# A change to a kernel

A Trainium2 kernel in raw Bass. Each change is traced through the code before it is run; then its result is given, and at the end why.

## The inputs

From the reference program:

~~~python
D_MODEL = 1024
BATCH = 1
SEQ = 512
DEPTH = 1
D_MIX = D_MODEL
D_ATTN = D_MIX // 2
D_LRU = D_MIX - D_ATTN
HEAD_DIM = 64
N_ATTN_HEADS = D_ATTN // HEAD_DIM
N_LRU_BLOCKS = 8
LRU_BLOCK = D_LRU // N_LRU_BLOCKS
CONV_WIDTH = 4
LRU_C = 8.0
Q_BLOCK = 128
N_GROUPS = 4
EXPERTS_PER_GROUP = 4
N_EXPERTS = N_GROUPS * EXPERTS_PER_GROUP
TOP_K_IN_GROUP = 2
D_EXPERT = D_MODEL // 2
LN_EPS = 1e-5
RMS_EPS = 1e-6
NEG_INF = -1e30
DEEPNORM_ALPHA = (2.0 * DEPTH) ** 0.25
DEEPNORM_BETA = (8.0 * DEPTH) ** -0.25
D_IN = 3 * D_ATTN + N_ATTN_HEADS + 2 * D_LRU
_first_inputs = first_inputs
_narrow_inputs = first_inputs
GRID_W = 64
CTX_LEN = 256
NA_HEADS = 8
NA_WIN_R = 8
NA_WIN_C = 16
GQA_HEADS = 8
GQA_KV_HEADS = 2
ROPE_THETA = 10000.0
N_EXPERTS_2 = 32
TOP_K = 4
D_FF = D_MODEL
SWIGLU_LIMIT = 7.0
SWIGLU_ALPHA = 1.702
EXPERT_BLOCK = 128
NORM_EPS = 1e-6
NA_WIDTH = NA_HEADS * HEAD_DIM
GQA_WIDTH = GQA_HEADS * HEAD_DIM
GQA_KV_WIDTH = GQA_KV_HEADS * HEAD_DIM
def setup_inputs(seed=0):
    out = dict(first_inputs(seed))
    for name, value in second_inputs(seed + 1).items():
        if name != "x":
            out[name + "_2"] = value
    return out
def setup_inputs(seed=0):
    import zlib
    import numpy as np
    out = dict(_drawn_inputs(seed))
    spreads = {}
    factors = {'ctx_2': 6.953,
     'c_ctx_2': 2.818,
     'b_mod_2': 8.0,
     'g_pre_mix_2': 8.0,
     'g_post_mix_2': 8.0,
     'g_pre_ffn_2': 8.0,
     'g_post_ffn_2': 28.038,
     'rpb_2': 51.382,
     'g_qnorm_2': 8.0,
     'g_knorm_2': 8.0,
     'b_router_2': 47.466,
     'b_gu_2': 43.319,
     'b_dn_2': 64.0}
    for name, (base, spread) in spreads.items():
        noise = np.random.default_rng([zlib.crc32(name.encode()), seed]).standard_normal(out[name].shape)
        drawn = base * np.exp(spread * noise) if base else spread * noise
        out[name] = __import__('jax').numpy.asarray(drawn.astype(out[name].dtype))
    for name, factor in factors.items():
        out[name] = (out[name] * factor).astype(out[name].dtype)
    return out
~~~

## The kernel

This version passes the check below. Parts that the changes do not touch are left out, as marked.

~~~python
from collections import namedtuple
from contextlib import ExitStack, contextmanager
import concourse.bass as bass
from concourse import mybir
F32 = mybir.dt.float32
F32R = mybir.dt.float32r
I32 = mybir.dt.int32
U32 = mybir.dt.uint32
ALU = mybir.AluOpType
ACT = mybir.ActivationFunctionType
AX = mybir.AxisListType
P = 128
D = 1024
KD = D // P
T = 512
TT = T // P
CTX = 256
TC = CTX // P
HD = 64
NH = 8
DA = 512
# ... lines 22 to 24 left out
HI_SLOTS = 3
# ... lines 26 to 45 left out
    before = nc.snapshot_sems()
# ... lines 47 to 62 left out
    s.after, s.offset, s.ahead, s.ahead_landed = after, offset, 0, ()
    s.raw = pieces([k.ring[:, i, :] for i in range(slots)], split)
    s.lo = pieces([k.ring_lo[:, i, :] for i in range(slots)], split)
    s.hi = pieces([k.hi_ring[:, i, :] for i in range(HI_SLOTS)] + list(more_hi), split)
# ... lines 67 to 74 left out
    dst = s.raw[c % slots]
    if len(src.shape) == 3:
        dst = dst.rearrange("p (a b) -> p a b", a=src.shape[1])
# ... lines 78 to 113 left out
def chunk_halves(pe, k, s, c, width, per=0, j=0):
    pe.wait_ge(s.lo_made, per * j + c + 1)
    hi = s.hi[c % len(s.hi)].rearrange("p (a b) -> p a b", b=width)
    lo = s.lo[c % len(s.lo)].rearrange("p (a b) -> p a b", b=width)
    return hi, lo
NBIAS = 6 * KD
COLUMNS = {}
def column_rows(a):
    rows = [("conv_w", a["conv_w"].rearrange("o w (j p) -> (o w j) p", p=P)),
            ("conv_b", a["conv_b"].rearrange("o (j p) -> (o j) p", p=P)),
            ("b_rg", a["b_rg"].rearrange("o (j p) -> (o j) p", p=P)),
            ("b_ig", a["b_ig"].rearrange("o (j p) -> (o j) p", p=P)),
            ("lam", a["lru_lambda"].rearrange("o (j p) -> (o j) p", p=P)),
            ("g_lru", a["g_lru"].rearrange("o (j p) -> (o j) p", p=P)),
# ... lines 128 to 133 left out
    at = 0
# ... lines 135 to 139 left out
    at = COLUMNS[name][0] + j
# ... lines 141 to 144 left out
class Modulation:
# ... lines 146 to 158 left out
    def load(self, pool, c):
        slot, n = self.place[c], self.use(c)
        if n:
            pool.wait_ge(self.s.acc, [b for b in range(c) if self.place[b] == slot][-1] + 1)
        _, w, _, piece = self.jobs[c // KD][0:4]
# ... lines 164 to 179 left out
    def sum(self, k, pe, jobs):
        for i in jobs:
            pe.wait_ge(self.s.acc, KD * (i + 1))
            if i >= 2:
                pe.wait_ge(self.s.reduced, i - 1)
            for kd in range(KD):
                bank = k.psum[:, self.pairs[i % 2] + kd // 4, P * (kd % 4):P * (kd % 4) + P]
                ins = pe.transpose(bank, self.acc[i % NACC][:, kd * P:(kd + 1) * P], k.ident[:])
            ins.then_inc(self.s.summed, 1)
    def put(self, k, dve, jobs):
        for i in jobs:
# ... lines 191 to 193 left out
            pair = k.psum[:, self.pairs[i % 2]:self.pairs[i % 2] + 2, :].rearrange("p b (m n) -> p (b m) n", n=P)
# ... lines 195 to 221 left out
def first_in(nc, k, a, xn, u, chunks, whole, ada, acc, later, held):
    rows, nrows = column_rows(a)
    outs = [(n, use, i) for n, ch in enumerate(chunks) for use in ch["uses"]
            for i in range(TT if use["kind"] == "T" else 2)]
    after = [sum(o[0] <= n for o in outs) for n in range(len(chunks))]
    at = k.small
# ... lines 228 to 234 left out
    turned, bias_turned = k.psum[:, 0, 0:nrows], k.psum[:, 1, 0:2 * NBIAS]
    direct = [k.psum[:, i, 0:KD] for i in range(2)]
    zeros = k.arena[0:1, ZEROS_AT:ZEROS_AT + RPB_PAD]
    PAIRS, TURN = (2, 4), (6, 7, 2, 3, 4, 5, 6, 7)
    with stage(nc) as ctx:
        s = sems(nc, ctx, "in1", "loaded", "made", "cols_turned", "copied", "sig", "done", "silu", "zero", "padded", "ready",
# ... lines 241 to 280 left out
        def _(pool):
            link = chain(pool, s.done)
            link(pool.memset(k.ident[:], 0.0))
            pool.affine_select(out=k.ident[:], in_=k.ident[:], compare_op=ALU.not_equal, fill=1.0, base=0,
                               pattern=[[-1, P]], channel_multiplier=1).then_inc(s.made, 1)
# ... lines 286 to 305 left out
            for c in range(len(mod.place)):
                if c == mod.early:
                    pool.wait_ge(s.turned, KD)
                mod.load(pool, c)
        @block.tensor
        def _(pe):
# ... lines 312 to 325 left out
            def turn_x(i):
                for t in range(TT):
                    ins = pe.transpose(k.psum[:, TURN[i], t * P:(t + 1) * P], xn[:, t, i * P:(i + 1) * P], k.ident[:])
                ins.then_inc(s.turned, 1)
            pe.wait_ge(s.loaded, 16 * (len(rows) + 2))
            pe.wait_ge(s.made, 1)
# ... lines 332 to 345 left out
            for kk in range(KD):
                if kk < 2:
                    pe.wait_ge(s.whole, kk + 1)
# ... lines 349 to 380 left out
        def _(act):
# ... lines 382 to 386 left out
            act.activation(k.silu[:], k.cols[:, COLUMNS["c1"][0]:COLUMNS["c1"][0] + 3 * KD], ACT.Sigmoid).then_inc(s.sig, 1)
# ... lines 388 to 393 left out
            for i in range(KD):
                act.wait_ge(s.turned, i + 1)
                if i >= 2:
                    act.wait_ge(s.u_lo, i - 1)
                act.activation(whole[i % 2], k.psum[:, TURN[i], :], ACT.Identity, bias=k.mod["sh1"][:, i:i + 1],
                               scale=k.mod["sc1"][:, i:i + 1]).then_inc(s.whole, 1)
                act.wait_ge(s.whole, i + 1)
                act.activation(u[0][:, i, :], whole[i % 2], ACT.Copy).then_inc(s.u_hi, 1)
# ... lines 402 to 415 left out
        def _(dve):
# ... lines 417 to 437 left out
            def put(i, name, extra):
                pair = k.psum[:, PAIRS[i]:PAIRS[i] + 2, :].rearrange("p b (m n) -> p (b m) n", n=P)
                dve.wait_ge(s.summed, i + 1)
                dve.tensor_reduce(total[i], pair, AX.X, ALU.add).then_inc(s.reduced, 1)
# ... lines 442 to 457 left out
            dve.tensor_copy(k.cols[:], turned).then_inc(s.copied, 1)
# ... lines 459 to 466 left out
            for t in range(TT):
                dve.tensor_scalar(xn[:, t, :], k.x[:, t, :], aggr[:, t, 0:1], rstd[:, t:t + 1],
                                  ALU.subtract, ALU.mult).then_inc(s.normed, 1)
# ... lines 470 to 479 left out
            for i in range(KD):
                dve.wait_ge(s.u_hi, i + 1)
                dve.tensor_tensor(u[1][:, i, :], whole[i % 2], u[0][:, i, :].bitcast(F32), ALU.subtract).then_inc(s.u_lo, 1)
# ... lines 483 to 494 left out
def normalise(nc, k, name, src, ntt, width, dst, centre, eps, gain=None, bias=None, store=None, gate=None):
    halves = width // 512
    with stage(nc) as ctx:
        s = sems(nc, ctx, name, "rows", "chain", "ready", "root", "done", "stored")
        at = k.small
# ... lines 500 to 584 left out
def gates_and_lru(nc, k, a, u, z, rest, small, cumulate, xb, gb, xc, r, ig, gl, out, fixed, mod_rows, mod):
# ... lines 586 to 588 left out
    with stage(nc) as ctx:
# ... lines 590 to 600 left out
        e, y, y2, log, turned = (small[:, 32 * i:32 * i + 32] for i in range(5))
# ... lines 602 to 606 left out
        def slot(n):
# ... lines 608 to 611 left out
        def _(pool):
# ... lines 613 to 627 left out
            pool.memset(fixed.parts[64:P].bitcast(F32), 0.0).then_inc(s.fixed, 1)
# ... lines 629 to 633 left out
        def _(sp):
# ... lines 635 to 642 left out
            def load_mod(n):
# ... lines 644 to 646 left out
                sp.dma_start(k.ring[:, slot(n), :], a["w_mod_2"][0, kd * P:(kd + 1) * P, c * CHUNK:(c + 1) * CHUNK]
                             ).then_inc(mod_landed[slot(n)], 16)
# ... lines 649 to 657 left out
        def _(dve):
            link = chain(dve, s.chain)
            def convolve(pair):
                for tap in (2, 1, 0):
                    for j in (2 * pair, 2 * pair + 1):
                        if tap == 2:
                            dve.wait_ge(s.taps, j + 1)
                        else:
                            dve.wait_ge(s.conv, 6 * pair + 2 * (2 - tap) + j % 2 - 1)
# ... lines 667 to 679 left out
            dve.wait_ge(s.turned, 1)
            link(dve.tensor_reduce(by_tile(turned), k.psum[:, 7, :].rearrange("p (t g m) -> p t m g", t=TT, g=GROUPS)[:, :, 0:NH, :],
                                   AX.X, ALU.add))
            dve.scalar_tensor_tensor(out=e, in0=turned, scalar=-1.0, in1=turned, op0=ALU.mult, op1=ALU.max).then_inc(s.absolute, 1)
# ... lines 684 to 688 left out
            for group in range(3):
                dve.tensor_tensor(padded[:, :, 32 * group:32 * group + NH], by_tile(turned), by_tile(log),
                                  ALU.subtract).then_inc(s.logged, 1)
# ... lines 692 to 705 left out
            dve.tensor_tensor(rest, summed, fixed.parts[0:NF].bitcast(F32), ALU.subtract).then_inc(s.part_rest, 1)
# ... lines 707 to 713 left out
        def _(pe):
            def modulate(n):
                c, kd = mod_chunks[n]
                if n >= 2:
                    pe.wait_ge(mod_landed[slot(n)], 16 * ((n - 2) // MOD_SLOTS + 1))
# ... lines 719 to 749 left out
            ins.then_inc(s.turned, 1)
# ... lines 751 to 761 left out
        def _(act):
# ... lines 763 to 795 left out
            act.activation(fixed.parts[0:NF], summed, ACT.Copy).then_inc(s.part_hi, 1)
# ... lines 797 to 800 left out
            act.activation(fixed.parts[32:32 + NH], rest[32:32 + NH], ACT.Copy).then_inc(s.part_hi, 1)
# ... lines 802 to 804 left out
            for b in range(CHUNK // 512):
                act.activation(mod_rows[32 * b:32 * b + 2, 0:512], k.psum[32 * b:32 * b + 2, 4, :], ACT.Copy)
            act.wait_ge(s.mod_used, len(mod_chunks))
            for b in (0, 1):
                act.activation(mod_rows[32 * b:32 * b + 2, 512:1024], k.psum[32 * b:32 * b + 2, 5, :], ACT.Copy)
def attend(nc, k, name, spec, probs, turned, make, first=(), ahead=()):
# ... lines 811 to 820 stand in the diff
        return (u - 4) // 2, (u - 4) % 2
    def leaving(u):
        return (u - 8) // TILES if u >= 8 and u % TILES == 0 and u < NU + 5 else None
    at, m = {}, len(first)
    for u in range(STEPS):
        if 2 <= u <= NU + 1:
            for i in range(len(parts(u - 2))):
                at["p", u - 2, i] = m
                m += 1
        for i in range(len(spec.late.get(u, ()))):
            at["l", u, i] = m
            m += 1
    needed = {}
    for u, groups in spec.late.items():
        for i, group in enumerate(groups):
            needed[group["by"]] = max(needed.get(group["by"], 0), at["l", u, i] + 1)
    logits = k.psum[:, 0:4, :].rearrange("p (b a) n -> p b (a n)", b=2)
    with stage(nc) as ctx:
        s = sems(nc, ctx, name, "scored", "biased", "max_ready", "exp_done", "inverted", "scaled", "turned", "rounded",
                 "split", "mixed", "out_hi", "out_lo")
        hooks = make(nc, ctx)
        neg_max, total, inverse = k.small[:, 0:2], k.small[:, 8:12], k.small[:, 16:20]
        block = ctx.enter_context(nc.Block())
        load_ahead(nc, k, block, name, ahead)
# ... lines 845 to 848 left out
        def bank(m, n):
            return k.psum[:, 4 + m % 2, 0:n]
        @block.gpsimd
        def _(pool):
            hooks.pool(pool)
        @block.tensor
        def _(pe):
            def fill(m, srcs):
                if m >= 2:
                    pe.wait_ge(s.split, m - 1)
                for i, src in enumerate(srcs):
                    ins = pe.transpose(k.psum[:, 4 + m % 2, i * P:(i + 1) * P], src, k.ident[:])
                ins.then_inc(s.turned, 1)
            def score(u):
                h, t = u // TILES, u % TILES
                if t == 0:
                    hooks.queries_ready(pe, h)
                if u in needed:
                    pe.wait_ge(s.split, needed[u])
                if u == 0 and first:
                    pe.wait_ge(s.split, len(first))
                if u >= 2:
                    pe.wait_ge(s.exp_done, u - 1)
                for cols, lhs, rhs, start, stop in spec.products(h, t):
                    ins = pe.matmul(logits[:, u % 2, cols], lhs, rhs, start=start, stop=stop)
                ins.then_inc(s.scored, 1)
            def turn_probs(u):
                pe.wait_ge(s.scaled, u + 1)
                for i, (g0, g1) in enumerate(parts(u)):
                    fill(at["p", u, i], [probs[u % 3][:, g * P:(g + 1) * P] for g in range(g0, g1)])
            def mix(pair, half):
                h = pair // 2
                last = 2 * pair + 1
                if half == 0:
                    pe.wait_ge(s.split, at["p", last, len(parts(last)) - 1] + 1)
                    if pair == 0:
                        hooks.values_ready(pe)
                    if pair % 2 == 0 and h >= 2:
                        pe.wait_ge(s.out_hi, h - 1)
                        if spec.splits:
                            pe.wait_ge(s.out_lo, h - 1)
                entries = spec.mix(h, pair % 2)
                middle = (len(entries) + 1) // 2
# ... lines 892 to 897 stand in the diff
                    ins = pe.matmul(dst, v_lo, p_hi, start=False, stop=n == len(entries) - 1)
                ins.then_inc(s.mixed, 1)
            for m, group in enumerate(first):
                fill(m, group["src"])
            for u in range(STEPS):
                if u < NU:
                    score(u)
                if 2 <= u <= NU + 1:
# ... lines 906 to 908 left out
                for i, group in enumerate(spec.late.get(u, ())):
                    fill(at["l", u, i], group["src"])
        @block.scalar
        def _(act):
            def rounded(m, dst, src):
                act.wait_ge(s.turned, m + 1)
                act.activation(dst, src, ACT.Copy).then_inc(s.rounded, 1)
            def exp(u):
                act.wait_ge(s.max_ready, u + 1)
                if u >= 3:
                    act.wait_ge(s.turned, at["p", u - 3, len(parts(u - 3)) - 1] + 1)
                if u >= 4:
                    act.wait_ge(s.inverted, u - 3)
                n = spec.n(u % TILES)
# ... lines 923 to 925 left out
            for m, group in enumerate(first):
                rounded(m, group["hi"], bank(m, group["hi"].shape[-1]))
            for u in range(STEPS):
                if 2 <= u <= NU + 1:
                    v = u - 2
                    if v >= 4 and v % 2 == 0:
# ... lines 932 to 938 stand in the diff
                for i, group in enumerate(spec.late.get(u, ())):
                    if group["after"]:
                        act.wait_ge(s.scored, group["after"])
                    rounded(at["l", u, i], group["hi"], bank(at["l", u, i], group["hi"].shape[-1]))
                hooks.act_step(act, u, s)
                if leaving(u) is not None:
                    h = leaving(u)
                    act.wait_ge(s.mixed, 4 * h + 4)
                    dst, rows = spec.out(h)[0], spec.out(h)[2]
                    act.activation(dst, k.psum[rows, 6 + h % 2, :], ACT.Copy).then_inc(s.out_hi, 1)
        @block.vector
        def _(dve):
            def rest(m, dst, src, half):
                dve.wait_ge(s.rounded, m + 1)
                dve.tensor_tensor(dst, src, half.bitcast(F32), ALU.subtract).then_inc(s.split, 1)
            def find_max(u):
                h, t = u // TILES, u % TILES
                dve.wait_ge(s.scored, u + 1)
                if spec.bias is not None:
                    part, bias = spec.bias(logits[:, u % 2, :], h, t)
# ... lines 959 to 969 left out
            def scale(u):
                part = probs[u % 3][:, 0:spec.n(u % TILES)]
# ... lines 972 to 974 left out
            for m, group in enumerate(first):
                rows = group["rows"]
                rest(m, group["lo"], k.psum[rows, 4 + m % 2, 0:group["lo"].shape[-1]], group["hi"][rows])
            for u in range(STEPS):
                if u < NU:
                    find_max(u)
                if 1 <= u <= NU:
                    invert(u - 1)
                    scale(u - 1)
                if 2 <= u <= NU + 1:
# ... lines 985 to 990 stand in the diff
                    m, rows = at["l", u, i], group["rows"]
                    rest(m, group["lo"], k.psum[rows, 4 + m % 2, 0:group["lo"].shape[-1]], group["hi"][rows])
                hooks.dve_step(dve, u, s)
                if spec.splits and leaving(u - 1) is not None:
                    h = leaving(u - 1)
                    out_hi, out_lo, rows = spec.out(h)
                    dve.wait_ge(s.out_hi, h + 1)
                    dve.tensor_tensor(out_lo, k.psum[rows, 6 + h % 2, :], out_hi.bitcast(F32), ALU.subtract).then_inc(s.out_lo, 1)
def forgetting_attention(nc, k, a, q, kf, v, o, fixed, mod_rows, bias_rows, following, raw):
    keys = k.ring_lo[:, 0:2, :].rearrange("p a n -> p (a n)").rearrange("p (s j n) -> p s j n", s=2, j=4)
    k_hi, k_lo = keys[:, 0], keys[:, 1]
    values = k.ring_lo[:, 2:4, :].rearrange("p a n -> p (a n)").rearrange("p (s b n) -> p s b n", s=2, b=TT)
    v_hi, v_lo = values[:, 0], values[:, 1]
    padded = fixed.padded
    probs, turned = probabilities(k)
# ... lines 1006 to 1011 stand in the diff
        q_hi, q_lo = padded[:, h % 2, 0, t * P:n], padded[:, h % 2, 1, t * P:n]
        key_hi, key_lo = k_hi[:, h // 2, 0:n], k_lo[:, h // 2, 0:n]
        return [(cols, fixed.neg[:, h, :], fixed.parts[:, 0:n], True, False), (cols, q_hi, key_hi, False, False),
                (cols, q_lo, key_hi, False, False), (cols, q_hi, key_lo, False, False),
                (last, fixed.ident, fixed.causal, False, True)]
    def mix(h, pair):
        cols = slice(P * (h // 2), P * (h // 2) + P)
        return [(v_hi[:, b, cols], v_lo[:, b, cols], b, int(b > 2 * pair), 2) for b in range(2 * pair + 2)]
    def out(h):
        rows = slice(HD * (h % 2), HD * (h % 2) + HD)
        return o[rows, h // 2, :], None, rows
    spec.products, spec.mix, spec.out = products, mix, out
    def make(nc, ctx):
        s = sems(nc, ctx, "fap", "k_hi", "k_lo", "v_hi", "v_lo", "q_hi", "q_lo", "rows_loaded", "gain_loaded", "row",
                 "rows_made", "rows_stored", "w_landed")
        hooks = Parts()
        def halves(h, which):
            rows = slice(HD * (h % 2), HD * (h % 2) + HD)
            return padded[rows, h % 2, which, :], q[rows, h // 2, :]
# ... lines 1031 to 1074 left out
        def q_lo(dve, h):
            dve.wait_ge(s.q_hi, h + 1)
            dst, src = halves(h, 1)
            dve.tensor_tensor(dst, src, halves(h, 0)[0].bitcast(F32), ALU.subtract).then_inc(s.q_lo, 1)
        def key_hi(act, j):
            act.activation(k_hi[:, j, :], kf[:, j, :], ACT.Copy).then_inc(s.k_hi, 1)
        def key_lo(dve, j):
            dve.wait_ge(s.k_hi, j + 1)
            dve.tensor_tensor(k_lo[:, j, :], kf[:, j, :], k_hi[:, j, :].bitcast(F32), ALU.subtract).then_inc(s.k_lo, 1)
        def value_hi(act, i):
            act.activation(v_hi[:, 2 * i:2 * i + 2, :], v[:, 2 * i:2 * i + 2, :], ACT.Copy).then_inc(s.v_hi, 1)
        def value_lo(dve, i):
            dve.wait_ge(s.v_hi, i + 1)
            dve.tensor_tensor(v_lo[:, 2 * i:2 * i + 2, :], v[:, 2 * i:2 * i + 2, :],
                              v_hi[:, 2 * i:2 * i + 2, :].bitcast(F32), ALU.subtract).then_inc(s.v_lo, 1)
# ... lines 1090 to 1118 left out
        hooks.values_ready = lambda pe: pe.wait_ge(s.v_lo, 2)
        return hooks
    attend(nc, k, "fa", spec, probs, turned, make)
def block_one_mixer(nc, k, a):
# ... lines 1123 to 1131 left out
    arena = k.arena
# ... lines 1133 to 1136 left out
    def area(first, n, cols, dtype=F32):
# ... lines 1138 to 1144 left out
    def put_f(dst, j0, offset=0, scale=1.0):
# ... lines 1146 to 1167 left out
    fixed.parts, fixed.third = tail[:, 1024:1024 + T], k.hi_ring[:, 0, 1024:1024 + T]
# ... lines 1169 to 1177 left out
    halves = [k.hi_ring[:, i, :].rearrange("p (j n) -> p j n", n=T) for i in range(3)] + [area(12288, 4, T, F32R)]
# ... lines 1179 to 1181 left out
    branches.whole = [x[:, j, :] for x in (o, lru) for j in range(4)]
    branches.gain = [col(k, name, j) for name in ("g_attn", "g_lru") for j in range(4)]
    branches.parts = (lru, o)
# ... lines 1185 to 1189 left out
    rows = [k.rows[:, 0, :]] + [k.ring[:, 4 + i // 2, D * (i % 2):D * (i % 2) + D] for i in range(4)]
# ... lines 1191 to 1193 left out
def wide(ap, axis, n):
    ap = ap.unsqueeze(axis)
    shape = list(ap.shape)
    shape[axis] = n
    return ap.broadcast_to(shape)
# ... lines 1199 to 1204 left out
def project_and_normalise(nc, k, name, first, mixed, weights, tmp, upper, lower, last, rows, routers, xn, u):
    W = sum(ws.shape[1] for ws, _ in routers)
    router, bias = router_weights(k, W), router_bias(k, W)
    at = k.small
# ... lines 1209 to 1212 left out
    hi, lo, raw = weights
    two = lambda t: x_rows(k.psum[:, 2 * (t % 2):2 * (t % 2) + 2, :])
    x_rows = lambda ap: ap.rearrange("p a n -> p (a n)")
    with stage(nc) as ctx:
        s = sems(nc, ctx, name, "rows", "router", "last", "w_hi", "w_lo", "multiplied", "emptied", "chain", "squared1", "inverted1",
# ... lines 1218 to 1221 left out
        def _(sp):
            if first:
                sp.dma_start(k.pair[0:4 * KD, 0, 0:P], first.columns[1]).then_inc(s.columns, 16)
            if last is not None:
                sp.dma_start(raw[3].rearrange("p (a b) -> p a b", a=last.shape[1]), last).then_inc(s.last, 16)
# ... lines 1227 to 1241 left out
        def _(pe):
# ... lines 1243 to 1286 left out
            def turn_tile(t):
# ... lines 1288 to 1293 left out
                ins.then_inc(s.turned, 1)
# ... lines 1295 to 1311 left out
        def _(act):
# ... lines 1313 to 1317 left out
            def put(t):
                act.wait_ge(s.turned, t + 1)
# ... lines 1320 to 1347 left out
            if first:
                for kk in range(KD):
                    if kk % 2 == 0:
                        act.activation(hi[kk // 2], raw[kk // 2], ACT.Copy).then_inc(s.w_hi, 1)
                    act.activation(mixed[0][kk], first.whole[kk], ACT.Copy, scale=first.gain[kk]).then_inc(s.m_hi, 1)
# ... lines 1353 to 1359 left out
            for c in range(upper, 4):
                if c == 3 and last is not None:
                    act.wait_ge(s.last, 16)
                act.activation(hi[c], raw[c], ACT.Copy).then_inc(s.w_hi, 1)
# ... lines 1364 to 1402 left out
        def _(dve):
# ... lines 1404 to 1470 left out
            if first:
                for kk in range(KD):
                    if kk % 2 == 0:
                        c = kk // 2
                        dve.wait_ge(s.w_hi, c + 1)
                        dve.tensor_tensor(lo[c], raw[c], hi[c].bitcast(F32), ALU.subtract).then_inc(s.w_lo, 1)
                    dve.wait_ge(s.m_hi, kk + 1)
                    dve.scalar_tensor_tensor(out=mixed[1][kk], in0=first.whole[kk], scalar=first.gain[kk],
                                             in1=mixed[0][kk].bitcast(F32), op0=ALU.mult, op1=ALU.subtract).then_inc(s.m_lo, 1)
# ... lines 1480 to 1488 left out
            for c in range(lower, 4):
                if c >= upper:
                    dve.wait_ge(s.w_hi, c - upper + 1)
                dve.tensor_tensor(lo[c], raw[c], hi[c].bitcast(F32), ALU.subtract).then_inc(s.w_lo, 1)
# ... lines 1493 to 1504 left out
def route(nc, k, name, experts, top, groups, m):
# ... lines 1506 to 1514 left out
    with stage(nc) as ctx:
# ... lines 1516 to 1519 left out
        at = [0]
# ... lines 1521 to 1566 left out
        def _(pool):
            pool.memset(k.arena[:, 0:D], 0.0)
            if biased:
                pool.wait_ge(s.weighed, 1)
                for r in range(top):
                    pool.tensor_tensor(shares[r], chosen[:, r], wide(R.weight[:, :, r], 2, E), ALU.mult).then_inc(s.comb, 1)
# ... lines 1573 to 1626 left out
        def _(dve):
# ... lines 1628 to 1710 left out
            for t in range(TT):
                for r in range(top):
                    pair = t * top + r
# ... lines 1714 to 1738 left out
    rows = w[bass.ds(e, 1)].rearrange(m.row_view, p=P)
# ... lines 1740 to 1744 left out
def experts(nc, k, name, m, ending):
# ... lines 1746 to 1756 left out
    at = [0]
    def take(n, rounded=False, rows=P):
        at[0] += n
        return (k.arena_r if rounded else k.arena)[0:rows, at[0] - n:at[0]]
    def tiles(n, rounded=False):
# ... lines 1762 to 1786 left out
    with stage(nc) as ctx:
# ... lines 1788 to 1794 left out
        PAIRS = (R.max_items - 1) // 2
# ... lines 1796 to 1866 left out
        def _(pe):
# ... lines 1868 to 1884 left out
            def up(p, half, c0, per, j, before=None):
                for i in range(KD // KPC):
# ... lines 1887 to 1895 left out
                    for kk in range(KPC):
                        kd = KPC * i + kk
                        for b in range(BANKS):
                            out = k.psum[:, UP + BANKS * half + b, :]
                            cols = slice(512 * b, 512 * b + 512)
# ... lines 1901 to 2041 left out
        def _(dve):
# ... lines 2043 to 2052 left out
            def lo_h(j):
                dve.wait_ge(s.h_hi, j + 1)
                part, banks = turned_banks(h_lo, FK)
                dve.tensor_tensor(part, banks, turned_banks(h_hi, FK)[0].bitcast(F32), ALU.subtract).then_inc(s.h_lo, 1)
# ... lines 2057 to 2072 left out
            def silu_up(j, used):
# ... lines 2074 to 2077 left out
                dve.sem_inc(s.h_part, 1)
            dve.sem_inc(ss.chunk_used, FIRST)
            if biased:
# ... lines 2081 to 2087 left out
                dve.tensor_tensor(bias_hl[32:64, :], bias_raw[32:64, :], bias_hl[32:64, :].bitcast(F32),
                                  ALU.subtract).then_inc(s.bias_lo, 1)
# ... lines 2090 to 2143 left out
    got = k.arena[:, 4096:4096 + 2 * TT * D].rearrange("p (m d) -> p m d", d=D)
    gate, gain, bias = k.rows[:, 0, :], k.rows[:, 1, :], k.pair.rearrange("p a n -> p (a n)")
    at = k.small
# ... lines 2147 to 2158 left out
        for i, (_, kind) in enumerate(con.chunks):
# ... lines 2160 to 2180 left out
        for i, (src, _) in enumerate(con.chunks):
# ... lines 2182 to 2286 left out
def combine_and_store(nc, k, y, gain_dram, gate_dram, out, finished, *rest):
# ... lines 2288 to 2294 left out
    HALF = D // 2
    def sync(sp, chunks):
# ... lines 2297 to 2301 left out
        for t in range(TT):
            for h in range(2):
                cols = slice(HALF * h, HALF * h + HALF)
                sp.wait_ge(s.done, 2 * t + h + 1)
                sp.dma_start(out[t * P:(t + 1) * P, cols], k.x[:, t, cols]).then_inc(s.stored, 16)
# ... lines 2307 to 2322 left out
    def vector(dve):
# ... lines 2324 to 2328 left out
        def apply(t):
# ... lines 2330 to 2332 left out
            for h in range(2):
                x, cols = k.x[:, t, HALF * h:HALF * h + HALF], slice(HALF * h, HALF * h + HALF)
                dve.tensor_tensor(x, x, total[:, t, cols], ALU.add).then_inc(s.done, 1)
# ... lines 2336 to 2348 left out
def context_tiles(k, a):
    c = Parts()
    c.src = a["ctx_2"].rearrange("o (t p) d -> p (o t) d", p=P)
    c.rows = k.arena[:, 16384:16384 + TC * D].rearrange("p (t d) -> p t d", t=TC)
    c.turned = k.arena[:, 19456:19456 + KD * CTX].rearrange("p (k n) -> p k n", k=KD)
# ... lines 2354 to 2357 left out
    KEYS = T + CTX
    ka = k.arena[:, 16384:16384 + 4 * KEYS].rearrange("p (j n) -> p j n", j=4)
    va = k.arena[:, 19456:19456 + (TT + TC) * DA].rearrange("p (t n) -> p t n", t=TT + TC)
# ... lines 2361 to 2386 left out
KV = 128
# ... lines 2388 to 2390 left out
def constants():
# ... lines 2392 to 2396 left out
    sees = [c >= q - 8, c >= q + 8, (c >= q - 8) & (c <= q + 7), c <= q - 9, c >= q + 8, c <= q + 7]
# ... lines 2398 to 2402 left out
    at = k.ring[:, 4:6, :].rearrange("p a n -> p (a n)")
    n = NH * GRID_H * 48
    return at[:, 0:n], at[:, n + P:n + P + 16 * STRIPS]
def bias_table(nc, k, table, copies):
    flat, mask = bias_rows_of(k)
    rows = flat.rearrange("p (m c) -> p m c", c=48)
# ... lines 2409 to 2414 left out
    with stage(nc) as ctx:
        s = sems(nc, ctx, "rpb", "flip", "rounded", "multiplied", "put")
# ... lines 2417 to 2424 left out
        def _(pe):
            pe.wait_ge(s.flip, 2)
            pe.wait_ge(s.rounded, 2)
# ... lines 2428 to 2436 left out
        def _(act):
            act.activation(ident_r, k.ident[:], ACT.Copy).then_inc(s.rounded, 1)
            act.activation(mask_r, mask, ACT.Copy).then_inc(s.rounded, 1)
# ... lines 2440 to 2449 left out
def second_in(nc, k, a, xn, u, chunks, qb, kb, tables, ahead):
# ... lines 2451 to 2456 left out
    after = [sum(o[0] <= n for o in outs) for n in range(len(chunks))]
# ... lines 2458 to 2464 left out
    whole = k.pair
# ... lines 2466 to 2468 left out
    with stage(nc) as ctx:
        s = sems(nc, ctx, "in2", "multiplied", "emptied", "turned", "whole", "u_hi", "u_lo", "rot_loaded", "q_mean", "q_root",
# ... lines 2471 to 2492 left out
        def _(pe):
            def turn_x(i):
                if i >= 2:
                    pe.wait_ge(s.whole, i - 1)
                for t in range(TT):
                    ins = pe.transpose(k.psum[:, 4 + i % 2, t * P:(t + 1) * P], xn[:, t, i * P:(i + 1) * P], k.ident[:])
                ins.then_inc(s.turned, 1)
# ... lines 2500 to 2532 left out
        def _(act):
            def put_x(i):
                act.wait_ge(s.turned, i + 1)
# ... lines 2536 to 2538 left out
                act.activation(out, psum, ACT.Identity, bias=k.mod["sh1_2"][:, i:i + 1],
                               scale=k.mod["sc1_2"][:, i:i + 1]).then_inc(s.whole, 1)
                act.wait_ge(s.whole, i + 1)
                act.activation(u[0][:, i, :], whole[:, i % 2, :], ACT.Copy).then_inc(s.u_hi, 1)
# ... lines 2543 to 2571 left out
        def _(dve):
            link = chain(dve, s.chain)
            def mean_of(src, n, mean, made):
# ... lines 2575 to 2578 left out
                dve.reciprocal(mean, mean).then_inc(made, 1)
# ... lines 2580 to 2600 left out
            for i in range(KD):
                dve.wait_ge(s.u_hi, i + 1)
                dve.tensor_tensor(u[1][:, i, :], whole[:, i % 2, :], u[0][:, i, :].bitcast(F32), ALU.subtract).then_inc(s.u_lo, 1)
            make_lo(dve, k, ss, 1)
            make_lo(dve, k, ss, 2)
            for n in range(len(chunks)):
# ... lines 2607 to 2620 left out
                if n == K_SCALE:
                    dve.wait_ge(s.k_root, 1)
                    scale_heads(kb, 2, k_rstd, g_k, 1.0, 0, TT + TC)
                if n == K_ROTATE:
                    for t in range(TT):
                        rotate(kb, 2, t)
                    dve.sem_inc(s.rotated, 1)
def to_grid(out, psum):
    return (out.rearrange("p (g r c) -> p r g c", g=TT, r=GRID_H), psum.rearrange("p (r g c) -> p r g c", r=GRID_H, g=TT))
def from_grid(out, psum):
# ... lines 2631 to 2638 stand in the diff
    k_hi, k_lo = keys[:, 0], keys[:, 1]
    values = k.ring_lo[:, 3:6, :].rearrange("p a n -> p (a n)").rearrange("p (s b n) -> p s b n", s=2, b=TT + TC)
    v_hi, v_lo = values[:, 0], values[:, 1]
    table = k.arena[:, 10240:10240 + NH * STRIPS * P].rearrange("p (h w n) -> p h w n", h=NH, w=STRIPS)
    padded = k.arena_r[:, 2048:4096].rearrange("p (b s n) -> p b s n", b=2, s=2)
    probs, turned = probabilities(k)
    spec = Parts()
# ... lines 2646 to 2651 stand in the diff
        q_hi, q_lo = padded[:, h % 2, 0, t * P:(t + 1) * P], padded[:, h % 2, 1, t * P:(t + 1) * P]
        pieces = [(0, T, KEYS), (CTX, near[t][0] * P, near[t][0] * P + 2 * P)]
        if len(near[t]) == 3:
            pieces.append((CTX + 2 * P, near[t][2] * P, near[t][2] * P + P))
        made = []
        for at, c0, c1 in pieces:
            cols = slice(at, at + c1 - c0)
            key_hi, key_lo = k_hi[:, h // 2, c0:c1], k_lo[:, h // 2, c0:c1]
            made += [(cols, q_hi, key_hi, True, False), (cols, q_lo, key_hi, False, False), (cols, q_hi, key_lo, False, True)]
        return made
    def bias(logits, h, t):
        part = logits[:, CTX:CTX + len(near[t]) * P].rearrange("p (w n) -> p w n", n=P)
        first, step = [(0, 3), (1, 1), (2, 1), (4, 1)][t]
        return part, table[:, h, first:first + (len(near[t]) - 1) * step + 1:step, :]
    def mix(h, pair):
        cols = slice(P * (h // 2), P * (h // 2) + P)
        tiles = (2 * pair, 2 * pair + 1)
# ... lines 2669 to 2675 stand in the diff
        return oat[0][rows, h // 2, :], oat[1][rows, h // 2, :], rows
    spec.products, spec.bias, spec.mix, spec.out = products, bias, mix, out
    def make(nc, ctx):
        s = sems(nc, ctx, "nap", "zeroed", "k_hi", "k_lo", "v_hi", "v_lo", "q_hi", "q_lo")
        hooks = Parts()
        def halves(h, which):
            rows = slice(HD * (h % 2), HD * (h % 2) + HD)
            return padded[rows, h % 2, which, :], qa[rows, h // 2, :]
        def pool(pool):
            for b in range(2):
                rows = slice(HD * (1 - b), HD * (1 - b) + HD)
                pool.memset(padded[rows, b, :, :].bitcast(F32), 0.0).then_inc(s.zeroed, 1)
        def q_hi(act, h):
            dst, src = halves(h, 0)
            act.activation(dst, src, ACT.Copy).then_inc(s.q_hi, 1)
        def q_lo(dve, h):
            dve.wait_ge(s.q_hi, h + 1)
            dst, src = halves(h, 1)
            dve.tensor_tensor(dst, src, halves(h, 0)[0].bitcast(F32), ALU.subtract).then_inc(s.q_lo, 1)
        def key_hi(act, j):
            act.activation(k_hi[:, j, :], ka[:, j, :], ACT.Copy).then_inc(s.k_hi, 1)
        def key_lo(dve, j):
            dve.wait_ge(s.k_hi, j + 1)
            dve.tensor_tensor(k_lo[:, j, :], ka[:, j, :], k_hi[:, j, :].bitcast(F32), ALU.subtract).then_inc(s.k_lo, 1)
        def value_hi(act, i):
            act.activation(v_hi[:, 2 * i:2 * i + 2, :], va[:, 2 * i:2 * i + 2, :], ACT.Copy).then_inc(s.v_hi, 1)
        def value_lo(dve, i):
            dve.wait_ge(s.v_hi, i + 1)
            dve.tensor_tensor(v_lo[:, 2 * i:2 * i + 2, :], va[:, 2 * i:2 * i + 2, :],
                              v_hi[:, 2 * i:2 * i + 2, :].bitcast(F32), ALU.subtract).then_inc(s.v_lo, 1)
# ... lines 2706 to 2736 left out
        hooks.values_ready = lambda pe: pe.wait_ge(s.v_lo, 3)
        return hooks
    attend(nc, k, "na", spec, probs, turned, make)
def grouped_attention(nc, k, a, qr, kr, kvb, obt):
    KEYS = T + CTX
    k_hi, k_lo = (k.arena_r[:, c:c + 2 * KEYS].rearrange("p (g n) -> p g n", g=2) for c in (10240, 11776))
    queries = k.arena_r[:, 13312:13312 + 1024].rearrange("p (b n) -> p b n", b=2)
    values = k.arena_r[:, 0:3072].rearrange("p (s b g w d) -> p s b g w d", s=2, b=TT + TC, g=2, w=2)
    v_hi, v_lo = values[:, 0], values[:, 1]
    v = kvb[:, :, KV:].rearrange("p b (g d) -> p b g d", d=HD)
# ... lines 2747 to 2752 stand in the diff
        dst, rows = queries[:, h % 2, :], slice(HD, P)
        return dict(src=[qr[:, t, h].rearrange("p w d -> p (w d)") for t in range(TT)], hi=dst, lo=dst[rows], rows=rows,
                    by=TT * h, after=TT * (h - 1) if h >= 2 else 0)
    def products(h, t):
        q, g = queries[:, h % 2, t * P:(t + 1) * P], h // 4
        made = []
        for c0, c1 in ((0, 512), (512, KEYS)):
            made += [(slice(c0, c1), q, k_hi[:, g, c0:c1], True, False), (slice(c0, c1), q, k_lo[:, g, c0:c1], False, True)]
# ... lines 2761 to 2768 stand in the diff
    def keys(g):
        made = []
        for b0, b1 in ((0, 4), (4, 6)):
            cols = slice(b0 * P, b1 * P)
            made.append(dict(src=[kr[:, b, g].rearrange("p w d -> p (w d)") for b in range(b0, b1)],
                             hi=k_hi[:, g, cols], lo=k_lo[:, g, cols], rows=slice(0, P), by=4 * TT * g, after=0))
        return made
    spec.products, spec.mix, spec.out = products, mix, out
    spec.late = {TT * h - 3: [asked(h)] for h in range(1, NH)}
    spec.late[6], spec.late[10] = keys(1)[0:1], keys(1)[1:2]
    first = [*keys(0), asked(0)]
    def make(nc, ctx):
        s = sems(nc, ctx, "gqp", "v_hi", "v_lo")
        hooks = Parts()
        def act_step(act, u, main):
            if u < 2:
                act.activation(v_hi[:, :, :, u], v, ACT.Copy).then_inc(s.v_hi, 1)
        def dve_step(dve, u, main):
            if u < 2:
                dve.wait_ge(s.v_hi, u + 1)
                dve.tensor_tensor(v_lo[:, :, :, u], v, v_hi[:, :, :, u].bitcast(F32), ALU.subtract).then_inc(s.v_lo, 1)
        hooks.sync, hooks.pool = None, lambda pool: None
        hooks.act = hooks.dve = lambda eng: None
        hooks.act_step, hooks.dve_step = act_step, dve_step
        hooks.queries_ready = lambda pe, h: None
        hooks.values_ready = lambda pe: pe.wait_ge(s.v_lo, 2)
        return hooks
    attend(nc, k, "gq", spec, probs, turned, make, first=first,
           ahead=[*(column_chunk(a[n][0], 512 * h, 512) for h in range(2) for n in ("w_out_a_2", "w_out_b_2")),
                  *(k.branch_gates[0, 512 * h:512 * h + 512, :].rearrange("(k p) n -> p k n", p=P) for h in range(2))])
def merge(nc, k, branches, gate_b, fourth, zt, following):
    gates = (k.ring[:, 4:6, :].rearrange("p a (k n) -> p (a k) n", n=T), gate_b)
    hi = [k.hi_ring[:, i, :] for i in range(HI_SLOTS)] + [fourth]
    raw, lo = [k.ring[:, i, :] for i in range(4)], [k.ring_lo[:, i, :] for i in range(4)]
    with stage(nc) as ctx:
# ... lines 2804 to 2827 left out
        def _(act):
            def z_hi(f):
                act.wait_ge(s.z, f + 1)
                out, whole = from_grid(zt[0][:, f, :], gates[0][:, f, :])
                act.activation(out, whole, ACT.Copy).then_inc(s.z_hi, 1)
            def next_hi(c):
                act.wait_ge(s.multiplied, 4 * c + 4)
                act.wait_ge(next_landed[c], 16)
                act.activation(hi[c], raw[c], ACT.Copy).then_inc(s.next_hi, 1)
            for c in range(4):
                act.activation(hi[c], raw[c], ACT.Copy).then_inc(s.w_hi, 1)
# ... lines 2839 to 2847 left out
        def _(dve):
            def lower(c):
                dve.wait_ge(s.w_hi, c + 1)
                dve.tensor_tensor(lo[c], raw[c], hi[c].bitcast(F32), ALU.subtract).then_inc(s.w_lo, 1)
# ... lines 2852 to 2861 left out
            def z_lo(f):
                dve.wait_ge(s.z_hi, f + 1)
                out, whole = from_grid(zt[1][:, f, :], gates[0][:, f, :])
# ... lines 2865 to 2889 left out
def block_two_mixer(nc, k, a):
    def area(first, n, cols, dtype=F32):
# ... lines 2892 to 2895 left out
    KEYS = T + CTX
    ka, va, kvb = area(16384, 4, KEYS), area(19456, TT + TC, DA), area(22528, TT + TC, 2 * KV)
    qa, qb = area(0, 4, T), area(2048, TT, DA)
    def use_f(dst, j0, first, uu, tokens, scale=1.0):
# ... lines 2900 to 2944 left out
    rows = [k.arena[:, 20480 + D * i:20480 + D * (i + 1)] for i in range(4)]
# ... lines 2946 to 2951 left out
def block_two_moe(nc, k, a, out):
    k.route.max_items = 47
    w_gu = a["w_gu_2"][0]
    m = Experts(width=1024, experts=32, top=4, gate=(w_gu, 0), up=(w_gu, 1024), down=a["w_dn_2"][0],
                row_view="a (k p) n -> p (a k) n", bias=[a["b_gu_2"][0], a["b_dn_2"][0]], down_bias=2048, swiglu=True,
                whole=(), x=k.xn_dram, y=k.y_dram, context=None, split=2)
# ... lines 2958 to 2960 left out
def program(nc, a, out):
    with ExitStack() as ctx:
# ... lines 2963 to 2969 left out
        k.hi_plain, k.hi_ring = sb_twice("hi_ring", [P, HI_SLOTS, CHUNK])
        k.x = sb("x", [P, TT, D])
        k.ident, k.ones, k.before, k.causal = (sb(n, [P, P]) for n in ("ident", "ones", "before", "causal"))
        k.neg_sel = sb("neg_sel", [P, NH, P])
        k.iota, k.token, k.half_row = sb("iota", [P, P]), sb("token", [P, TT]), sb("half_row", [64, 1])
        k.rows = sb("rows", [P, 2, D])
        k.pair = sb("pair", [P, 2, 512])
        k.small = sb("small", [P, 128])
        k.cols = sb("cols", [P, column_rows(a)[1]])
# ... lines 2979 to 2985 left out
        k.arena, k.arena_r = sb_twice("arena", [P, ARENA])
# ... lines 2987 to 2990 left out
        k.route.last, k.route.weight = sb("last", [P, 1], I32), sb("weight", [P, TT, 4])
# ... lines 2992 to 2997 left out
        k.xn_dram = nc.dram_tensor("xn_dram", (T, D), F32).ap()
        k.y_dram = nc.dram_tensor("y_dram", (4 * T + P, D), F32).ap()
# ... lines 3000 to 3026 left out
~~~

## The check

Each version is built for the chip and then run in the instruction-level simulator with its race detector on. The run must end, and the outputs must be finite and agree with the reference within bounds. A version can fail by a data race, a semaphore race, a deadlock, NaN or inf, wrong values, a read of memory that it has not written, or a refusal by the build. The simulator fills memory that was never written with NaN and refuses most reads of bytes that still belong to an earlier tile.

## Change 1, to the kernel above

~~~diff
--- before.py
+++ after.py
@@ -811,10 +811,12 @@
     HEADS, TILES = NH, TT
     NU = HEADS * TILES
     STEPS = NU + 6
-    hi, lo = turned
+    hi, lo, plain = turned
     def parts(u):
         blocks = spec.n(u % TILES) // P
         return [(g, min(g + 4, blocks)) for g in range(0, blocks, 4)]
+    def whole(g):
+        return g >= spec.whole
     def mixing(u):
         if u < 4 or u > NU + 3:
             return None
@@ -892,6 +894,9 @@
                 for n in (range(middle) if half == 0 else range(middle, len(entries))):
                     v_hi, v_lo, slot, e0, e1 = entries[n]
                     dst = k.psum[:, 6 + h % 2, 256 * (pair % 2) + e0 * P:256 * (pair % 2) + e1 * P]
+                    if whole(slot):
+                        ins = pe.matmul(dst, v_hi, plain[:, pair % 2, slot, e0 * P:e1 * P], start=n == 0, stop=n == len(entries) - 1)
+                        continue
                     p_hi, p_lo = (x[:, pair % 2, slot, e0 * P:e1 * P] for x in (hi, lo))
                     pe.matmul(dst, v_hi, p_hi, start=n == 0, stop=False)
                     pe.matmul(dst, v_hi, p_lo, start=False, stop=False)
@@ -932,7 +937,7 @@
                         act.wait_ge(s.mixed, v - 2)
                     for i, (g0, g1) in enumerate(parts(v)):
                         m = at["p", v, i]
-                        dst = hi[:, (v // 2) % 2, g0:g1, (v % 2) * P:(v % 2 + 1) * P]
+                        dst = (plain if whole(g0) else hi)[:, (v // 2) % 2, g0:g1, (v % 2) * P:(v % 2 + 1) * P]
                         rounded(m, dst, bank(m, (g1 - g0) * P).rearrange("p (g n) -> p g n", n=P))
                 if u < NU:
                     exp(u)
@@ -985,6 +990,10 @@
                     v = u - 2
                     for i, (g0, g1) in enumerate(parts(v)):
                         m = at["p", v, i]
+                        if whole(g0):
+                            dve.wait_ge(s.rounded, m + 1)
+                            dve.sem_inc(s.split, 1)
+                            continue
                         dst, half = (x[:, (v // 2) % 2, g0:g1, (v % 2) * P:(v % 2 + 1) * P] for x in (lo, hi))
                         rest(m, dst, bank(m, (g1 - g0) * P).rearrange("p (g n) -> p g n", n=P), half)
                 for i, group in enumerate(spec.late.get(u, ())):
@@ -1006,6 +1015,7 @@
     spec = Parts()
     spec.n = lambda t: (t + 1) * P
     spec.splits, spec.bias, spec.late = False, None, {}
+    spec.whole = SLOTS_OF
     def products(h, t):
         n = (t + 1) * P
         cols, last = slice(0, n), slice(n - P, n)
@@ -2631,8 +2641,9 @@
     return (out.rearrange("p (r g c) -> p g r c", r=GRID_H, g=TT), psum.rearrange("p (g r c) -> p g r c", g=TT, r=GRID_H))
 SLOTS_OF = 6
 def probabilities(k):
-    turned = k.hi_ring.rearrange("p a n -> p (a n)").rearrange("p (s b g n) -> p s b g n", s=2, b=2, g=SLOTS_OF)
-    return [k.rows[:, 0, :], k.rows[:, 1, :], k.pair.rearrange("p a n -> p (a n)")], (turned[:, 0], turned[:, 1])
+    turned, plain = (t.rearrange("p a n -> p (a n)").rearrange("p (s b g n) -> p s b g n", s=2, b=2, g=SLOTS_OF)
+                     for t in (k.hi_ring, k.hi_plain))
+    return [k.rows[:, 0, :], k.rows[:, 1, :], k.pair.rearrange("p a n -> p (a n)")], (turned[:, 0], turned[:, 1], plain[:, 0])
 def neighbour_attention(nc, k, a, qa, ka, va, oat):
     KEYS = T + CTX
     keys = k.ring_lo[:, 0:3, :].rearrange("p a n -> p (a n)").rearrange("p (s j n) -> p s j n", s=2, j=4)
@@ -2646,6 +2657,7 @@
     near = [(0, 1), (0, 1, 2), (2, 3, 1), (2, 3)]
     held = [(0, 1, 2), (2, 3, 1)]
     spec.n = lambda t: CTX + len(near[t]) * P
+    spec.whole = 4
     spec.splits = True
     spec.late = {}
     def products(h, t):
@@ -2669,7 +2681,7 @@
         made = []
         for slot, b in enumerate((TT, TT + 1, *held[pair])):
             sees = [e for e in range(2) if b >= TT or b in near[tiles[e]]]
-            made.append((v_hi[:, b, cols], v_lo[:, b, cols], slot, sees[0], sees[-1] + 1))
+            made.append(((va if slot >= spec.whole else v_hi)[:, b, cols], v_lo[:, b, cols], slot, sees[0], sees[-1] + 1))
         return made
     def out(h):
         rows = slice(HD * (h % 2), HD * (h % 2) + HD)
@@ -2747,6 +2759,7 @@
     probs, turned = probabilities(k)
     spec = Parts()
     spec.n = lambda t: KEYS
+    spec.whole = 4
     spec.splits = True
     spec.bias = None
     def asked(h):
@@ -2761,8 +2774,8 @@
         return made
     def mix(h, pair):
         g = h // 4
-        return [(v_hi[:, b, g].rearrange("p w d -> p (w d)"), v_lo[:, b, g].rearrange("p w d -> p (w d)"), b, 0, 2)
-                for b in range(TT + TC)]
+        return [(wide(v[:, b, g], 1, 2) if b >= spec.whole else v_hi[:, b, g].rearrange("p w d -> p (w d)"),
+                 v_lo[:, b, g].rearrange("p w d -> p (w d)"), b, 0, 2) for b in range(TT + TC)]
     def out(h):
         rows = slice(HD * (h % 2), HD * (h % 2) + HD)
         return obt[0][rows, h // 2, :], obt[1][rows, h // 2, :], rows
~~~

### Trace

1. The hunks, in order.
 - `attend` head: unpacks `hi, lo, plain = turned` and adds `whole(g)`, which tests `g >= spec.whole`.
 - `mix`: for a whole slot, one matmul of `v_hi` by `plain` replaces three. It targets PSUM banks 6 and 7.
 - ACT loop: a whole part is copied into `plain` instead of `hi`; `rounded` is still incremented.
 - DVE loop: a whole part gets `dve.wait_ge(s.rounded, m + 1)` and `dve.sem_inc(s.split, 1)` in place of the subtraction.
 - Forgetting attention: `spec.whole = SLOTS_OF`, which is 6.
 - `probabilities`: adds a view of `k.hi_plain`.
 - Neighbour attention: `spec.whole = 4`; `mix` hands `va` for slot 4.
 - Grouped attention: `spec.whole = 4`; `mix` hands `wide(v[:, b, g], 1, 2)` for b of 4 and 5.

2. Names and shapes. `SLOTS_OF` is a module name, read at call time. `hi_ring` splits as 2*2*6*256 = 6144 columns, and `k.hi_plain` comes from the same `sb_twice("hi_ring", [P, HI_SLOTS, CHUNK])`, so `plain[:, 0]` has the shape of `hi`. The generator yields two views, as unpacked. Forgetting attention has at most 4 blocks, so `whole(g)` is never true there and it behaves as before.

3. Which parts are whole? In neighbour attention `spec.n` gives 4, 5, 5, 4 blocks for t = 0..3. `parts` gives (0,4) for t = 0 and 3, and (0,4),(4,5) for t = 1 and 2. Grouped attention has 6 blocks: (0,4),(4,6). Every part lies wholly on one side of 4, so testing `g0` in ACT and DVE agrees with testing `slot` in `mix`.

4. Is every byte of `plain` that is read also written? Pair 0, slot 4 is block 2, seen by tile 1 only: e0 = 1, e1 = 2. ACT writes columns `(v % 2) * P` for v = 1, which is 128:256. Pair 1, slot 4 is block 1, seen by tile 2 only: columns 0:128, written for v = 2. Grouped attention writes slots 4 and 5 for both halves. `lo` in those slots is no longer written, and the `continue` skips its read.

5. Are the operands legal? For whole slots both matmul operands are float32: `va` or `v`, with `plain`. The stationary operand `wide(v[:, b, g], 1, 2)` is 128 partitions by 2 by 64 with a zero step on the free axis, so 128 columns; partitions still come from dim 0. The moving operand is at most 256 columns, within one bank. In neighbour attention `start` is false for n = 4 and `stop` is true there, so the group ends on the plain matmul. Grouped attention ends on slot 5. `ins` is set on each path before `ins.then_inc(s.mixed, 1)`. Numerically, v times p in full fp32 replaces a three-term split, at no loss.

6. Do `va` and `v` live until the last mix? Formerly only the rounding steps of those stages are printed as reading them. `va` is 19456 to 22528, `v` lies in 22528 to 24064. The areas of `oat` and `obt` are set in omitted lines, so overlap cannot be settled from the visible code. None of the printed buffers of these stages (`padded`, `table`, `values`, `queries`, `k_hi`) overlaps them.

7. Reuse of a `plain` slot: ACT still runs `act.wait_ge(s.mixed, v - 2)` on even v >= 4, and the new matmul is or precedes the instruction that increments `mixed`, matmuls finishing in order. That write-after-read closes.

8. Now the count of `split`. Formerly each m was incremented by a tensor_tensor's completion on DVE, so `split >= x` meant that parts 0..x-1 had left their banks. The new increment rides on no engine instruction. The Trainium skill (PSUM page) states that semaphore operations are executed on the sequencer, which waits only until earlier instructions are dispatched, not complete. Does the `wait_ge` before it restore the order?

9. By hand, neighbour attention: m0 is u = 0 (4 blocks); m1 and m2 are u = 1 (512 and 128 columns); m3 and m4 are u = 2. DVE issues `rest(0)`, `rest(1)`, then `wait_ge(s.rounded, 3)`, then `sem_inc`. `rounded` reaches 3 through ACT's copy of m2. That copy needs `turned >= 3`, so PE's `fill(2)`, which needs `split >= 1`, met by m0. Nothing on that path waits for `rest(1)`.

10. Timing allows it: `rest(1)` is a 512-column PSUM read, near (120 + 512)/0.96, about 660 ns; ACT's copy of 128 columns takes near (172 + 128)/1.2, 250 ns. Once bank 4 is turned, `rounded` can reach 3 while `rest(1)` is still running. The `sem_inc` then raises `split` to 2 from m0 and m2.

11. Who waits for 2? `fill(3)` runs `pe.wait_ge(s.split, 2)`, intending m0 and m1. It then transposes into bank 4 + 3 % 2 = 5, the bank that `rest(1)` still reads. So the wait can be met by either the completion of m1 or the increment for m2. The consequence would be a PE write against a DVE read of one bank. Waits for the full count, as in `mix` for pair 0 (`split >= 3`), stay sound because all three increments are needed.

12. Grouped attention repeats the pattern at every u: part (0,4) subtracts, part (4,6) only increments, and the fill two places after the subtraction waits for the count that either can supply. Other `dve.sem_inc` uses, such as `s.rotated`, stand among omitted lines and say nothing of ordering here.

13. Weighing: operands, shapes and coverage close. The unordered `sem_inc` on `split` does not, and it arises at the first five-block tile. The forecast is a semaphore race, with a bank conflict as its consequence. What remains uncertain is whether the detector treats a DVE semaphore increment as following earlier DVE work, and where `oat` lies.

Verdict before the run: it fails with a semaphore race (chance of passing: 40 in 100).

### Result

The version was refused by the build.

~~~text
AssertionError: matmul: the stationary operand (lhsT) lowers to [[24832, 128], [0, 2], [1, 64]], which must be a [K, M] pattern with exactly one free dimension (got 3 dims including the partition dim); slice or rearrange lhsT so its free dims merge (the compiler back end: "RHS AP can only have one free dimension")
  line 2809, in grouped_attention: attend(nc, k, "gq", spec, probs, turned, make, first=first,
  line 856, in attend: @block.tensor
  line 913, in _: mix(*mixing(u))
  line 898, in mix: ins = pe.matmul(dst, v_hi, plain[:, pair % 2, slot, e0 * P:e1 * P], start=n == 0, stop=n == len(entries) - 1)
~~~

## Trying a fix

The message refuses `lhsT` lowered to `[[24832, 128], [0, 2], [1, 64]]`. 24832 is the partition step and 128 the partitions; `[0, 2]` and `[1, 64]` are two free dims, where exactly one is allowed. They come from `wide(v[:, b, g], 1, 2)` in grouped attention's `mix`. A zero step followed by 64 unit steps cannot merge. Step 5 counted 128 columns but missed this rule. Neighbour attention's `va[:, b, cols]` has one free dim, so that stage was built first and passed. A repair can supply unrounded values repeated contiguously. The change leaves blocks 4 and 5 of `v_lo` unread, so they can hold the copy through `k.arena`. Steps 8 to 12 found a further fault, also mended here: the bare `dve.sem_inc(s.split, 1)` can precede the previous `rest`, so it needs a wait for the m earlier increments.

~~~diff
--- before.py
+++ after.py
@@ -993,4 +993,5 @@
                         if whole(g0):
                             dve.wait_ge(s.rounded, m + 1)
+                            dve.wait_ge(s.split, m)
                             dve.sem_inc(s.split, 1)
                             continue
@@ -2757,4 +2758,5 @@
     v_hi, v_lo = values[:, 0], values[:, 1]
     v = kvb[:, :, KV:].rearrange("p b (g d) -> p b g d", d=HD)
+    v_plain = k.arena[:, 0:3072].rearrange("p (s b g w d) -> p s b g w d", s=2, b=TT + TC, g=2, w=2)[:, 1]
     probs, turned = probabilities(k)
     spec = Parts()
@@ -2775,5 +2777,5 @@
     def mix(h, pair):
         g = h // 4
-        return [(wide(v[:, b, g], 1, 2) if b >= spec.whole else v_hi[:, b, g].rearrange("p w d -> p (w d)"),
+        return [((v_plain if b >= spec.whole else v_hi)[:, b, g].rearrange("p w d -> p (w d)"),
                  v_lo[:, b, g].rearrange("p w d -> p (w d)"), b, 0, 2) for b in range(TT + TC)]
     def out(h):
@@ -2800,10 +2802,12 @@
             if u < 2:
                 dve.wait_ge(s.v_hi, u + 1)
-                dve.tensor_tensor(v_lo[:, :, :, u], v, v_hi[:, :, :, u].bitcast(F32), ALU.subtract).then_inc(s.v_lo, 1)
+                n = spec.whole
+                dve.tensor_tensor(v_lo[:, 0:n, :, u], v[:, 0:n], v_hi[:, 0:n, :, u].bitcast(F32), ALU.subtract).then_inc(s.v_lo, 1)
+                dve.tensor_copy(v_plain[:, n:TT + TC, :, u], v[:, n:TT + TC]).then_inc(s.v_lo, 1)
         hooks.sync, hooks.pool = None, lambda pool: None
         hooks.act = hooks.dve = lambda eng: None
         hooks.act_step, hooks.dve_step = act_step, dve_step
         hooks.queries_ready = lambda pe, h: None
-        hooks.values_ready = lambda pe: pe.wait_ge(s.v_lo, 2)
+        hooks.values_ready = lambda pe: pe.wait_ge(s.v_lo, 4)
         return hooks
     attend(nc, k, "gq", spec, probs, turned, make, first=first,
~~~

`v_plain[:, b, g]` merges to 128 contiguous columns, in bytes that `v_lo` already owned. Two DVE instructions per step over two steps raise `v_lo` to 4, which `values_ready` awaits. Exactly m increments of `split` precede part m, so the new wait cannot deadlock and orders the bare increment. What remains is the longer life of `va`, whose overlap with `oat` cannot be read from the printed code, and the mixing of float32 and float32r matmuls in one accumulation group. Chance of passing: 77 in 100.

The patched version failed with a data race.

~~~text
RaceCondition: Single-core race (core 0)
READ(sb_arena) without proper synchronization with prior op WRITE(sb_arena_r_51) which is DVE instruction #1026, but this READ is only synchronized with DVE instructions through #1025.
Prior Instruction I-8626 : DVE TensorTensor wait:S[na_out_hi]>=7 out=[dt.float32r@sb_arena_r_51_set+19968:[[24832, 64], [1, 512]]] in=[dt.float32@psum_all_set+3072:[[4096, 64], [1, 512]], dt.float32@sb_arena_r_51_set+17920:[[24832, 64], [1, 512]]] op=AluOpType.subtract  update:S[na_out_lo]++1
Current Instruction I-7884 :  PE Matmult out=[dt.float32@psum_all_set+3840:[[4096, 128], [1, 128]]] in=[dt.float32@sb_hi_ring_set+2560:[[6144, 128], [1, 128]], dt.float32@sb_arena_set+20352:[[24832, 128], [1, 128]]] start_tensor_calc=False stop_tensor_calc=True tile_size=(128, 128) tile_position=(0, 0)  update:S[na_mixed]++1
~~~

### A second try, on top of the first

The refusal is gone and this run reports neither `split` nor the new copy; a fault that the refusal hid now shows, the overlap step 6 left open. The prior write is DVE's `out_lo` for h = 6 (`na_out_hi` >= 7), at 19968 to 20480. `va` starts at 19456 with 512 columns per block, so this is exactly block 1. The current read is PE's matmul at 20352 = 19968 + 384: block 1, head columns 384:512. Its output offset 3840 is bank 7, second half, hence h = 7, pair 1, slot 4, which the change hands to `va`. DVE may overwrite it once head 6 is out. A repair can hold that write until all 32 increments of `mixed`. Earlier heads write at most 19456 to 19968, block 0, which no plain matmul reads. Waiting avoids moving left-out areas.

~~~diff
--- before.py
+++ after.py
@@ -1006,4 +1006,6 @@
                     out_hi, out_lo, rows = spec.out(h)
                     dve.wait_ge(s.out_hi, h + 1)
+                    if h == HEADS - 2:
+                        dve.wait_ge(s.mixed, 4 * HEADS)
                     dve.tensor_tensor(out_lo, k.psum[rows, 6 + h % 2, :], out_hi.bitcast(F32), ALU.subtract).then_inc(s.out_lo, 1)
 def forgetting_attention(nc, k, a, q, kf, v, o, fixed, mod_rows, bias_rows, following, raw):
~~~

DVE reaches head 6's `out_lo` at u = 33, after its last `find_max`, `scale` and probability part. Head 7's mixes need only six `out_lo` increments, and ACT's head 7 output needs only `mixed`, so no cycle forms. Bank 6 is not refilled after head 6, so a late read stays valid. The same wait is harmless in grouped attention. The remaining risks are a later stage never yet reached and the numeric bounds. Chance of passing: 82 in 100.

The patched version passed the check.

The run confirms the three mends together, not each alone, and the patched version was not run on a chip. The patch cures the refusal and the overwrite and keeps the whole slots of the change. The wait at `h == HEADS - 2` gives up the overlap of head 6's `out_lo` with head 7's mixes. Grouped attention does not need it, since `v_plain` is a copy. No run of a program that builds leaves out the wait on `s.split`, so none shows the fault that it guards against.

## Why change 1 failed

The rule that decides the first case is the build's: outside the DoubleRow modes, a stationary operand must have exactly one free dimension. Two free dims of more than one element each merge only where the outer step equals the inner step times the inner count, here 1 * 64 = 64, and the zero step here does not equal that. Before the change, `v_hi` held both copies along `w`, so its `"p w d -> p (w d)"` merged.

The second fault rests on another rule: a buffer may be reused only after its last reader. Before the change, the last printed reads of `va` were those of `value_hi` and `value_lo`, and `values_ready` made the mixes wait for those halves. The area could then take `oat`. The change made the mixes read `va` itself up to the last head, while `out_lo` still waited only for `out_hi` of its own head. Nothing ordered that write after head 7's matmul.

On a chip. The build refuses this version, so no program exists and nothing reaches a chip.

The trace in hindsight. Step 5 went wrong. It described `wide(v[:, b, g], 1, 2)` as "128 partitions by 2 by 64 with a zero step on the free axis, so 128 columns" and counted it legal. It assumed that the right number of elements is enough for a stationary operand. Step 13 repeats the error where it says that the operands close, and so it forecasts the wrong failure.

Step 6 asked the right question, whether `va` lives until the last mix, and left it open because the areas of `oat` stand in omitted lines. Step 13 kept it only as an uncertainty. The race report supplied the missing addresses: the overlap is real.

Step 12 errs as well: `dve.sem_inc(s.rotated, 1)` is printed, in `second_in`, not left out.

The semaphore race of steps 8 to 13 was not run, since the build stopped first. The code and the PSUM page make it likely. For `fill(3)` the increment for m2 is ordered neither after that wait nor after the increment of m1 that the wait counts. In the patched version `dve.wait_ge(s.split, m)` orders it after all the earlier increments.

To carry over. When a change hands a broadcast view to a matmul as its stationary operand, write out its step and count pairs and check that the free dims merge into one; a zero-step repeat of a longer run does not. When a change makes a later step read a source instead of its copy, find what next writes over that source and what orders the write after the new last read.
